# A change to a kernel

A Trainium2 kernel in raw Bass. Each change is traced through the code before it is run; then its result is given, and at the end why.

## The inputs

From the reference program:

~~~python
D_MODEL = 1024
BATCH = 1
SEQ = 512
DEPTH = 2
GRID_W = 64
CTX_LEN = 256
N_MIXERS = 2
N_FNET_LAYERS = (DEPTH + 1) // 2
N_RWKV_LAYERS = DEPTH // 2
N_VRES_LAYERS = N_RWKV_LAYERS - 1
FNET_GROUPS = 4
FNET_GROUP_DIM = D_MODEL // FNET_GROUPS
HEAD_SIZE = 64
N_HEADS = D_MODEL // HEAD_SIZE
D_DECAY_LORA = 64
D_AAA_LORA = 64
D_MV_LORA = 32
D_GATE_LORA = 128
N_DIRS = 2
N_EXPERTS = 16
D_EXPERT = 1024
CAPACITY_FACTOR = 2
NORM_EPS = 1e-6
LNX_EPS = 64e-5
HEAD_DIM = 64
N_GROUP_HEADS = 4
GROUP_WIDTH = N_GROUP_HEADS * HEAD_DIM
MIX_WIDTH = 4 * GROUP_WIDTH
MLA_Q_RANK = 256
MLA_KV_RANK = 128
MLA_NOPE = 64
MLA_ROPE = 32
MLA_V = 64
SWA_KV_HEADS = 2
SWA_WINDOW = 128
IDX_HEADS = 8
IDX_DIM = 32
DSA_TOPK = 256
FOX_HEADS = 4
D_FF = 4 * D_MODEL
ROPE_THETA = 10000.0
Q_BLOCK = 128
EPS = 1e-6
IN_WIDTH = sum(IN_SPLITS)
_drawn_inputs = setup_inputs
def setup_inputs(seed=0):
    out = dict(first_inputs(seed))
    for name, value in second_inputs(seed + 1).items():
        if name != "x":
            out[name + "_2"] = value
    return out
def setup_inputs(seed=0):
    import zlib
    import numpy as np
    out = dict(_drawn_inputs(seed))
    spreads = {}
    factors = {'ada_b': 3.033,
     'fnet_bo': 7.535,
     'rw_w1': 3.38,
     'rw_w2': 3.361,
     'rw_lnx_b': 8.0,
     'mla_q_norm_2': 8.0,
     'mla_kv_norm_2': 5.794,
     'swa_sinks_2': 8.0,
     'fox_b_f_2': 3.88}
    for name, (base, spread) in spreads.items():
        noise = np.random.default_rng([zlib.crc32(name.encode()), seed]).standard_normal(out[name].shape)
        drawn = base * np.exp(spread * noise) if base else spread * noise
        out[name] = __import__('jax').numpy.asarray(drawn.astype(out[name].dtype))
    for name, factor in factors.items():
        out[name] = (out[name] * factor).astype(out[name].dtype)
    return out
~~~

## The kernel

This version passes the check below. Parts that the changes do not touch are left out, as marked.

~~~python
import concourse.bass as bass
from concourse import mybir
from contextlib import ExitStack, contextmanager
import math
import numpy as np
D = 1024
KT = D // 128
NX, NC = 512, 256
NE = 16
CAPX, CAPC = 2 * NX // NE, 2 * NC // NE
FILL = CAPX + CAPC
HALF = 512
RING = 3
ADA_SLABS, FNET_SLABS, EXPERT_SLABS, RWKV_SLABS, LAYER_SLABS = 24, 4, 6, 10, 24
SLABS = ADA_SLABS + FNET_SLABS + 2 * NE * EXPERT_SLABS + RWKV_SLABS + 2 * LAYER_SLABS
WORK = 24 * 1024 + 256 + NX
LORA_SLAB = ADA_SLABS + FNET_SLABS + NE * EXPERT_SLABS + 7
CH, GC = 64, 4
# ... lines 19 to 41 left out
for _name, _w in [("cos64", 512), ("sin64", 512), ("cos32", 512), ("sin32", 512), ("rot64", 128), ("rot32", 128),
                  ("causal", 896), ("window", 896), ("upto", 896)]:
    TAB2[_name] = (_n, _n + _w)
# ... lines 45 to 52 stand in the diff
}
class Tally:
# ... lines 55 to 57 left out
    def at(self, more=0):
        v = self.n + more
# ... lines 60 to 65 stand in the diff
    def __init__(self, eng, K):
        self.eng, self.K = eng, K
        self.t = {k: Tally() for k in ("slab", "filled", "fed", "asked", "answered", "afilled", "masked", "weighted", "normalised")}
        self.bank, self.abank, self.width = 0, 0, 8
    def add(self, name):
        self.t[name].n += 1
        return 1
    def next(self, name):
        self.t[name].n += 1
        return self.t[name].at()
    def first_bank(self):
        self.bank = 0
        return self.t["filled"].at()
    def reuses(self):
        return self.bank >= self.width
    def reused(self):
        return self.t["filled"].at(1 - self.width)
    def next_bank(self):
        self.bank += 1
        return self.K.banks[(self.bank - 1) % self.width]
    def split_banks(self):
        self.bank, self.abank, self.width = 0, 0, 4
# ... lines 88 to 97 left out
        i, per = self.pair
# ... lines 99 to 104 left out
        for i, per in turn.loops:
# ... lines 106 to 111 left out
    def loop(self, name, turns):
        first = {k: t.n for k, t in self.t.items()}
        with self.eng.Fori(0, turns) as i:
            for k, t in self.t.items():
                t.loops.append((i, PER[name].get(k, 0)))
            yield i
            for k, t in self.t.items():
                t.loops.pop()
                got = t.n - first[k]
                if got and got != PER[name].get(k, 0):
                    self.K.wrong.add((name, k, got))
                if got:
                    t.n = first[k] + PER[name].get(k, 0) * turns
def build(nc, slabs_d, vecs_d, tabs1_d, tabs2_d, aux_d, x_d, ctx_d, out_d, spill_d):
# ... lines 126 to 130 left out
    with stack:
        def sb(name, shape):
            return stack.enter_context(nc.sbuf_tensor(name, shape, f32))
        def sem(name):
            return stack.enter_context(nc.semaphore(name))
        ring = [sb(f"ring{s}", [128, KT, HALF]) for s in range(RING)]
        resx, resc = sb("resx", [128, KT, NX]), sb("resc", [128, KT, NC])
        hx, hc = sb("hx", [128, KT, NX]), sb("hc", [128, KT, NC])
        vecs, tabs1 = sb("vecs_sb", [128, NVEC]), sb("tabs1_sb", [128, NTAB1])
        mod = sb("mod", [128, 2, 6, KT, 2])
        cell = sb("cell", [1, 1])[:, :]
        work = sb("work", [128, WORK])
# ... lines 143 to 148 stand in the diff
            wrong = set()
            banks = P
        K.ring = ring
        def vec(name):
            return vecs[:, VEC[name][0]:VEC[name][1]]
        def tab(name):
            return tabs1[:, TAB1[name][0]:TAB1[name][1]]
        def cut(whole, at, *shape):
            n = math.prod(shape)
            v = whole[:, at:at + n]
            if len(shape) == 2:
                v = v.rearrange("p (a b) -> p a b", a=shape[0])
            if len(shape) == 3:
                v = v.rearrange("p (a b c) -> p a b c", a=shape[0], b=shape[1])
            return v
        def flat(t):
            return t[:, :, :].rearrange("p a b -> p (a b)")
        ident, ones, headones = tab("ident"), tab("ones"), tab("headones")
# ... lines 167 to 181 left out
        htok = cut(work, 0, 6, D)
        o = 6 * D
        aff_wide, o = cut(work, o, 6, NE + 2), o + 6 * (NE + 2)
# ... lines 185 to 209 stand in the diff
        Vx, o = cut(work, o, KT, NX), o + KT * NX
# ... lines 211 to 218 left out
        NT, MT, QB, QK, BK, AM = ([] for _ in range(6))
# ... lines 220 to 242 left out
        T = MT
# ... lines 244 to 255 left out
        eye2 = tab("eye2")
# ... lines 257 to 322 left out
        PAIR_ACT += [(n_, d_, b_) for d_, b_, _ in UNITS for n_ in ("BK", "At")]
        PAIR_ACT += [("MV", d_, b_) for d_, b_, _ in UNITS]
        PAIR_ACT += [("T", d_, l_, b_) for l_ in range(1, 6) for d_, b_, _ in UNITS]
# ... lines 326 to 331 stand in the diff
        def _(sp):
            sp.dma_start(vecs[:, :], vecs_d).then_inc(tables_loaded, 16)
            sp.dma_start(tabs1[:, :], tabs1_d).then_inc(tables_loaded, 16)
            sp.dma_start(resx[:, :, :], x_d.rearrange("(k p) t -> p k t", p=128)).then_inc(tables_loaded, 16)
            sp.dma_start(resc[:, :, :], ctx_d.rearrange("(k p) t -> p k t", p=128)).then_inc(tables_loaded, 16)
            for s in range(RING):
                sp.dma_start(flat(ring[s]), slabs_d[s]).then_inc(slab_loaded[s], 16)
            rounds = SLABS // RING
            with sp.Fori(1, rounds) as i:
                for s in range(RING):
                    sp.wait_ge(slab_used, i * RING + (s - RING + 1))
                    sp.dma_start(flat(ring[s]), slabs_d[i * RING + s]).then_inc(slab_loaded[s], 16)
            for n in range(rounds * RING, SLABS):
                sp.wait_ge(slab_used, n - RING + 1)
                sp.dma_start(flat(ring[n % RING]), slabs_d[n]).then_inc(slab_loaded[n % RING], 16)
        @block.tensor
        def _(pe):
            me = Side(pe, K)
            t = me.t
            def mm(out, lhsT, rhs, k, n):
                return pe.matmul(out, lhsT, rhs, start=(k == 0), stop=(k == n - 1))
            def square_sums(parts):
                pe.wait_ge(fed, me.next("fed"))
                pe.wait_ge(drained, me.first_bank())
                for sq, n, w in parts:
                    if me.reuses():
                        pe.wait_ge(drained, me.reused())
# ... lines 359 to 424 left out
            for f in range(KT):
                g, half = f // 2, f % 2
                for seg, tiles in ((0, range(0, 4)), (1, range(4, 6))):
# ... lines 428 to 431 left out
                    for part in range(2):
                        for j, tt in enumerate(tiles):
                            at = g * 512 + part * 256 + half * 128
# ... lines 435 to 441 left out
            pe.drain().then_inc(slab_used, 2)
            pe.wait_ge(fed, me.next("fed"))
            pe.wait_ge(drained, me.first_bank())
            for _ in range(2):
                dense(None, [(hx, NX), (hc, NC)])
            def moe(l, ctx):
                tiles = 6 if ctx else 4
                S_ = CAPX + CAPC if ctx else CAPX
                W = NX + NC * ctx
                square_sums([(sqx, KT, NX)] + [(sqc, KT, NC)] * ctx)
                pe.wait_ge(fed, me.next("fed"))
                pe.wait_ge(drained, me.first_bank())
                def htile(k, tt):
                    return hx[:, k, tt * 128:(tt + 1) * 128] if tt < 4 else hc[:, k, (tt - 4) * 128:(tt - 3) * 128]
                if me.reuses():
                    pe.wait_ge(drained, me.reused())
# ... lines 458 to 470 left out
                if me.reuses():
                    pe.wait_ge(drained, me.reused())
                b = me.next_bank()
                for tt in range(tiles):
                    m = pe.transpose(b[:, tt * NE:(tt + 1) * NE], slot[0:NE, tt * 128:(tt + 1) * 128], ident[0:NE, 0:NE])
# ... lines 476 to 560 stand in the diff
            lora = me.next_slab()
            for j, what, mt, ns in W_MIX:
                segs = [(256, NX)] if what in "rg" else [(256, NX), (0, NC)]
                for half in range(ns):
                    if what in "wag":
                        w, first = lora, 128 * "wag".index(what)
                    else:
                        pe.wait_ge(slab_loaded[me.slot()], me.landed())
                        w, first = me.next_slab(), 0
                    pe.wait_ge(drained, me.first_bank())
# ... lines 571 to 581 left out
                    if what not in "wav":
                        pe.drain().then_inc(slab_used, 1)
            pe.wait_ge(slab_loaded[me.slot()], me.landed())
# ... lines 585 to 587 left out
            two = (slice(0, 64), slice(64, 128))
            def heads2(out, lhsT, rhs, k=0, n=1):
                for r in two:
# ... lines 591 to 599 stand in the diff
                for _ in range(n):
                    mm(K.banks[me.bank % me.width][:, :], headones, HG, 0, 1)
            def head_sums(x):
                pe.wait_ge(drained, me.reused())
                mm(me.next_bank()[:, :], headones, x, 0, 1).then_inc(filled, me.add("filled"))
            with me.loop("pair", KT) as i:
                me.pair = (i, {"dve": PER["pair"]["filled"], "act": PER["pair"]["afilled"]})
                pe.wait_ge(fed, me.next("fed"))
                pe.wait_ge(drained, me.first_bank())
                me.split_banks()
                for a, n in ((0, NC), (NC, NX)):
                    mm(me.next_bank()[:, 0:n], headones, ksq[:, a:a + n], 0, 1).then_inc(filled, me.add("filled"))
                for d in range(2):
                    rows = two[d]
# ... lines 614 to 776 left out
            with me.loop("layer", 2):
# ... lines 778 to 838 left out
                    mm(b[:, :], tab2(f"rot{d}"), tile(tl, j), 0, 1).then_inc(filled, me.add("filled"))
# ... lines 840 to 862 left out
                            mm(b[:, 0:k1 - k0], tile(qt, qj)[rows, q], tile(kt_, kj)[rows, k0:k1], 0, 1).then_inc(filled, me.add("filled"))
# ... lines 864 to 897 left out
                for half in range(2):
                    banks = [me.next_bank() for _ in range(4)]
                    for kg in range(4):
# ... lines 901 to 907 left out
                        pe.drain().then_inc(slab_used, 1)
            square_sums([(sq2, KT, NX)])
        @block.scalar
        def _(act):
            me = Side(act, K)
            t = me.t
            def root(x):
                act.wait_ge(asked, me.next("asked"))
                act.activation(x, x, ACT.Sqrt)
                act.drain().then_inc(answered, me.add("answered"))
            act.wait_ge(tables_loaded, 64)
            act.wait_ge(fed, 1)
            act.activation(cs[:, :, 0:2], vec("c").rearrange("p (k j) -> p k j", j=2), ACT.Silu)
            act.drain().then_inc(answered, me.add("answered"))
            root(rstd)
            def moe(l, ctx):
                tiles = 6 if ctx else 4
                S_ = CAPX + CAPC if ctx else CAPX
                root(rstd[:, 0:NX + NC * ctx])
# ... lines 927 to 940 stand in the diff
            act.dma_start(spill_d, rxf).then_inc(spilled, 16)
            for what, dst in (("w", HW), ("g", HG)):
                act.wait_ge(asked, me.next("asked"))
# ... lines 944 to 948 left out
                act.drain().then_inc(answered, me.add("answered"))
# ... lines 950 to 1034 left out
        def _(v):
            me = Side(v, K)
            t = me.t
            def pass_on():
                v.memset(cell, 0.0)
            def tt(out, a, b, op):
                v.tensor_tensor(out, a, b, op)
            def ts(out, a, s1, op0, s2=None, op1=None):
                if op1 is None:
                    v.tensor_scalar(out, a, s1, None, op0)
                else:
                    v.tensor_scalar(out, a, s1, s2, op0, op1)
            def stt(out, a, s, b, op0, op1):
                v.scalar_tensor_tensor(out, a, s, b, op0, op1)
            def bc(x, *shape):
                return x.to_broadcast(list(shape))
# ... lines 1051 to 1130 left out
            for f in range(KT):
                for res, h, n, j in (segx, segc):
                    v.wait_ge(filled, me.next("filled"))
                    b = me.next_bank()
                    ts(tmp[:, 0:n], b[:, 0:n], vec("fnet_bo")[:, f:f + 1], ALU.add, mod[:, 0, 2, f, j:j + 1], ALU.mult)
                    v.drain().then_inc(drained, 1)
                    tt(res[:, f, :], res[:, f, :], tmp[:, 0:n], ALU.add)
                    v.drain()
            def moe(l, ctx):
                tiles = 6 if ctx else 4
                S_ = CAPX + CAPC if ctx else CAPX
                W = NX + NC * ctx
                segs = [segx, segc] if ctx else [segx]
                norm(segs, [sqx, sqc], rstd, modulated(l, 1))
                v.drain().then_inc(fed, me.add("fed"))
                me.first_bank()
# ... lines 1147 to 1154 left out
                v.drain().then_inc(asked, me.add("asked"))
                v.wait_ge(answered, me.next("answered"))
# ... lines 1157 to 1179 left out
                for a, n, cap, first in ((0, NX, CAPX, 0.0), (NX, NC, CAPC, float(CAPX)))[:1 + ctx]:
                    part = left[0:NE, a:a + n]
# ... lines 1182 to 1199 left out
                v.drain().then_inc(drained, 1)
                v.memset(aff_wide[:, :, NE:NE + 2], 0.0)
# ... lines 1202 to 1293 stand in the diff
            hxg = hx[:, :, :].rearrange("p k (r c) -> p k r c", c=64)
# ... lines 1295 to 1771 left out
def shape_tables():
# ... lines 1773 to 1795 left out
        half = d // 2
# ... lines 1797 to 1822 left out
    first = np.zeros((128, 4096))
# ... lines 1824 to 1826 left out
def lay_out(i):
# ... lines 1828 to 1830 left out
    slabs = np.zeros((SLABS, 128, 4096), f)
    n = 0
    def add(w):
        nonlocal n
        k, cols = w.shape
        for c in range(0, cols, 512):
            part = w[:, c:c + 512]
# ... lines 1838 to 1851 stand in the diff
    n += 2
# ... lines 1853 to 1865 left out
    cols = [np.arange(e - s, e) for s, e in zip(sizes, ends)]
    (acq, ackv, akr, bq, bk, bv, cq, ck, cv, cqi, cki, cw, dq, dk, dv, df) = cols
    swap = np.concatenate([np.arange(64 * h, 64 * h + 64) for h in (0, 2, 1, 3)])
    order = np.concatenate([acq, ackv, bq[swap], bk, cq, ck, cqi, dq, dk, np.tile(akr, 4), np.tile(cki, 4), bv, cv, dv, cw, df])
# ... lines 1870 to 1916 left out
~~~

## The check

Each version is built for the chip and then run in the instruction-level simulator with its race detector on. The run must end, and the outputs must be finite and agree with the reference within bounds. A version can fail by a data race, a semaphore race, a deadlock, NaN or inf, wrong values, a read of memory that it has not written, or a refusal by the build. The simulator fills memory that was never written with NaN and refuses most reads of bytes that still belong to an earlier tile.

## Change 1, to the kernel above

~~~diff
--- before.py
+++ after.py
@@ -45,8 +45,8 @@
     _n += _w
 NTAB2 = _n
 PER = {
-    "expert_ctx": dict(slab=12, filled=32, fed=7, asked=4, answered=4),
-    "expert": dict(slab=12, filled=24, fed=7, asked=4, answered=4),
+    "expert_ctx": dict(slab=12, fed=1),
+    "expert": dict(slab=12, fed=1),
     "pair": dict(slab=0, filled=95, fed=27, asked=4, answered=4, afilled=62, masked=36),
     "layer": dict(slab=24, filled=271, fed=10, asked=22, answered=21, afilled=64, weighted=16, normalised=16),
     "ada": dict(slab=3, filled=3, fed=0, asked=0, answered=0),
@@ -60,6 +60,37 @@
         for i, per in self.loops:
             v = i * per + v
         return v
+EX_PE = {
+    True: ["xs0", "xs1", "xsc", "putx", "putc", "g0", "u0", "g1", "T0", "u1", "T1", "d0", "d1",
+           "sx0", "sx1", "sx2", "sx3", "sc0", "sx4", "sx5", "sx6", "sx7", "sc1"],
+    False: ["xs0", "xs1", "putx", "g0", "u0", "g1", "T0", "u1", "T1", "d0", "d1"] + [f"sx{_f}" for _f in range(8)],
+}
+EX_DVE = {
+    True: ["xs0", "xs1", "xsc", "putx", "putc", "hid0", "hid1", "ys0", "ys1",
+           "sx0", "sx1", "sx2", "sx3", "sc0", "sx4", "sx5", "sx6", "sx7", "sc1"],
+    False: ["xs0", "xs1", "putx", "hid0", "hid1", "ys0", "ys1"] + [f"sx{_f}" for _f in range(8)],
+}
+EX_ACT = ["g0", "g1", "T0", "T1"]
+EX_BANK = {
+    True: {
+        "xs0": (0, "dve", "sx3", 1), "xs1": (1, "dve", "sc0", 1), "xsc": (2, "dve", "sc0", 1),
+        "putx": (3, "dve", "sc1", 1), "putc": (4, "dve", "sx5", 1),
+        "g0x": (5, "dve", "sx6", 1), "g0c": (6, "dve", "sx7", 1), "u0x": (7, "dve", "sc1", 1), "u0c": (0, "dve", "xs0", 0),
+        "g1x": (1, "dve", "xs1", 0), "g1c": (2, "dve", "xsc", 0), "T0x": (3, "dve", "putx", 0), "T0c": (4, "dve", "putc", 0),
+        "u1x": (5, "act", "g0", 0), "u1c": (6, "act", "g0", 0), "d0x": (7, "dve", "hid0", 0), "d0c": (0, "dve", "hid0", 0),
+        "T1x": (1, "act", "g1", 0), "T1c": (2, "act", "g1", 0), "d1x": (3, "act", "T0", 0), "d1c": (4, "act", "T0", 0),
+        "sx0": (5, "dve", "hid1", 0), "sx1": (6, "dve", "hid1", 0), "sx2": (7, "dve", "ys0", 0), "sx3": (0, "dve", "ys0", 0),
+        "sc0a": (1, "act", "T1", 0), "sc0b": (2, "act", "T1", 0), "sx4": (3, "dve", "ys1", 0), "sx5": (4, "dve", "ys1", 0),
+        "sx6": (5, "dve", "sx0", 0), "sx7": (6, "dve", "sx1", 0), "sc1a": (7, "dve", "sx2", 0), "sc1b": (3, "dve", "sx4", 0),
+    },
+    False: {
+        "xs0": (0, "dve", "ys0", 1), "xs1": (1, "act", "T1", 1), "putx": (2, "dve", "ys1", 1),
+        "g0x": (3, "dve", "sx5", 1), "u0x": (4, "dve", "sx6", 1), "g1x": (5, "dve", "sx7", 1), "T0x": (6, "dve", "sx3", 1),
+        "u1x": (7, "dve", "sx4", 1), "d0x": (0, "dve", "xs0", 0), "T1x": (1, "dve", "xs1", 0), "d1x": (2, "dve", "putx", 0),
+        "sx0": (3, "act", "g0", 0), "sx1": (4, "dve", "hid0", 0), "sx2": (5, "act", "g1", 0), "sx3": (6, "act", "T0", 0),
+        "sx4": (7, "dve", "hid1", 0), "sx5": (3, "dve", "sx0", 0), "sx6": (4, "dve", "sx1", 0), "sx7": (5, "dve", "sx2", 0),
+    },
+}
 def place_in(order, name):
     return order.index(name) + 1
 class Side:
@@ -143,6 +174,7 @@
         P = [stack.enter_context(nc.psum_tensor(f"bank{i}", [128, 512], f32)) for i in range(8)]
         slab_loaded = [sem(f"slab_loaded{s}") for s in range(RING)]
         filled_act, drained_act, masked, spilled, pe_steps, weighted, normalised = (sem(n) for n in ("filled_act", "drained_act", "masked", "spilled", "pe_steps", "weighted", "normalised"))
+        ex_filled, ex_drained, ex_drained_act = (sem(n) for n in ("ex_filled", "ex_drained", "ex_drained_act"))
         slab_used, filled, drained, fed, mix_used = (sem(n) for n in ("slab_used", "filled", "drained", "fed", "mix_used"))
         asked, answered, tables_loaded, aux_loaded, stored = (sem(n) for n in ("asked", "answered", "tables_loaded", "aux_loaded", "stored"))
         class K:
@@ -185,25 +217,26 @@
         stok, o = cut(work, o, 6, NE + 2), o + 6 * (NE + 2)
         aff = aff_wide[:, :, 0:NE]
         amax, o = cut(work, o, 6), o + 6
-        affe, o = cut(work, o, 2, 6), o + 12
         affT, o = cut(work, o, 768), o + 768
         left, o = cut(work, o, 768), o + 768
         slot, o = cut(work, o, 768), o + 768
         top8, o = cut(work, o, 8), o + 8
         pickx, o = cut(work, o, 4, 2 * CAPX), o + 8 * CAPX
         pickc, o = cut(work, o, 2, 2 * CAPC), o + 4 * CAPC
-        xtok, o = cut(work, o, D), o + D
-        ctok, o = cut(work, o, D // 2), o + D // 2
-        eselx, o = cut(work, o, 2 * CAPX), o + 2 * CAPX
-        eselc, o = cut(work, o, 2 * CAPC), o + 2 * CAPC
-        xsT, o = [cut(work, o + j * KT * 96, KT, 96) for j in range(2)], o + 2 * KT * 96
-        hid, o = [cut(work, o + j * KT * 96, KT, 96) for j in range(2)], o + 2 * KT * 96
-        gact, o = cut(work, o, 4, 96), o + 4 * 96
+        wpickx, o = cut(work, o, 4, 2 * CAPX), o + 8 * CAPX
+        wpickc, o = cut(work, o, 2, 2 * CAPC), o + 4 * CAPC
+        xsTx, o = cut(work, o, KT, 2 * CAPX), o + KT * 2 * CAPX
+        xsTc, o = cut(work, o, KT, 2 * CAPC), o + KT * 2 * CAPC
+        gactx, o = cut(work, o, 2, HALF), o + 2 * HALF
+        gactc, o = cut(work, o, 2, HALF // 2), o + HALF
+        hidx, o = cut(work, o, HALF), o + HALF
+        hidc, o = cut(work, o, HALF // 2), o + HALF // 2
+        hidTx, o = cut(work, o, KT, 2 * CAPX), o + KT * 2 * CAPX
+        hidTc, o = cut(work, o, KT, 2 * CAPC), o + KT * 2 * CAPC
         putx, o = cut(work, o, NX), o + NX
         putc, o = cut(work, o, NC), o + NC
-        gate, o = cut(work, o, 2), o + 2
         ysx, o = cut(work, o, D), o + D
-        ysc, o = cut(work, o, D), o + D
+        ysc, o = cut(work, o, 2, HALF // 2), o + HALF
         ones768, o = cut(work, o, 768), o + 768
         Rx, o = cut(work, 0, KT + 1, NX), (KT + 1) * NX
         Kx, o = cut(work, o, KT, NX), o + KT * NX
@@ -326,6 +359,18 @@
         PAIR_ACT += [("WU", d_, b_) for d_, b_, _ in UNITS]
         def mask_no(d, l, b):
             return 6 * l + 3 * d + b + 1
+        def ex_count(order, l, i, name, first=0):
+            per = {c: len(order[c]) if isinstance(order, dict) else len(order) for c in (True, False)}
+            names = order[l == 0] if isinstance(order, dict) else order
+            return i * per[l == 0] + (first + (NE // 2 * per[True] if l else 0) + place_in(names, name))
+        def ex_pe(l, i, name):
+            return ex_count(EX_PE, l, i, name)
+        def ex_dve(l, i, name):
+            return ex_count(EX_DVE, l, i, name, len(EX_DVE[True]))
+        def ex_act(l, i, name):
+            return ex_count(EX_ACT, l, i, name)
+        def ex_bank(l, name):
+            return P[EX_BANK[l == 0][name][0]]
         W_MIX = [(1, "w", 1, 1), (4, "a", 1, 1), (5, "g", 1, 1), (0, "r", 4, 2), (2, "k", 4, 2), (3, "v", 4, 2)]
         block = stack.enter_context(nc.Block())
         @block.sync
@@ -476,85 +521,110 @@
                 m.then_inc(filled, me.add("filled"))
                 pe.wait_ge(fed, me.next("fed"))
                 pe.wait_ge(drained, me.first_bank())
-                def bank():
-                    pe.wait_ge(drained, me.reused())
-                    return me.next_bank()
                 def slab():
                     pe.wait_ge(slab_loaded[me.slot()], me.landed())
                     return me.next_slab()
-                with me.loop("expert_ctx" if ctx else "expert", NE // 2):
-                    for half in range(2):
-                        b = bank()
-                        for tt in range(4):
-                            m = mm(b[:, :], pickx[:, tt, :], htok[:, tt, half * 512:(half + 1) * 512], tt, 4)
-                        m.then_inc(filled, me.add("filled"))
-                    if ctx:
-                        b = bank()
+                with me.loop("expert_ctx" if ctx else "expert", NE // 2) as i:
+                    def bank(name):
+                        b, engine, step, before = EX_BANK[ctx][name]
+                        if engine == "dve":
+                            pe.wait_ge(ex_drained, ex_dve(l, i - before, step))
+                        else:
+                            pe.wait_ge(ex_drained_act, ex_act(l, i - before, step))
+                        return P[b]
+                    def rows_x(b, stationary, w, k):
+                        for j in range(2):
+                            m = mm(b[64 * j:64 * j + 64, :], stationary[:, k, 64 * j:64 * j + 64], w[:, 4 * j + k % 4, :], k, KT)
+                        return m
+                    def rows_c(b, stationary, w, k):
                         for half in range(2):
-                            for tt in range(2):
-                                m = mm(b[half * 64:half * 64 + 64, :], pickc[:, tt, :], htok[:, 4 + tt, half * 512:(half + 1) * 512], tt, 2)
-                        m.then_inc(filled, me.add("filled"))
-                    b = bank()
-                    for j in range(2):
-                        for tt in range(4):
-                            out = b[0:CAPX, j:j + 1] if ctx else b[j * CAPX:(j + 1) * CAPX, 0:1]
-                            m = mm(out, pickx[:, tt, j * CAPX:(j + 1) * CAPX], affe[:, j, tt:tt + 1], tt, 4)
+                            for j in range(2):
+                                s = 64 * half + 32 * j
+                                m = mm(b[s:s + 32, 0:256], stationary[:, k, 32 * j:32 * j + 32], w[:, 4 * j + k % 4, 256 * half:256 * half + 256], k, KT)
+                        return m
+                    def first_half(bx, bcx, sx, sc):
+                        w = slab()
+                        for k in range(4):
+                            m = rows_x(bx, sx, w, k)
                         if ctx:
-                            for tt in range(2):
-                                m = mm(b[CAPX:S_, j:j + 1], pickc[:, tt, j * CAPC:(j + 1) * CAPC], affe[:, j, 4 + tt:5 + tt], tt, 2)
-                    if ctx:
-                        m = mm(b[0:2 * CAPC, NC:2 * NC], eselc[0:NE, :], slot[0:NE, NX:W], 0, 1)
-                    m.then_inc(filled, me.add("filled"))
-                    mm(bank()[:, 0:NX], eselx[0:NE, :], slot[0:NE, 0:NX], 0, 1).then_inc(filled, me.add("filled"))
+                            for k in range(4):
+                                m = rows_c(bcx, sc, w, k)
+                        m.then_inc(slab_used, 1)
+                    def second_half(bx, bcx, sx, sc):
+                        w = slab()
+                        if ctx:
+                            for k in range(4, 8):
+                                rows_c(bcx, sc, w, k)
+                        for k in range(4, 8):
+                            m = rows_x(bx, sx, w, k)
+                        m.then_inc(ex_filled, 1)
+                    def turned(h):
+                        bx = bank(f"T{h}x")
+                        for q in range(4):
+                            m = mm(bx[:, q * 128:(q + 1) * 128], hidx[:, q * 128:(q + 1) * 128], ident, 0, 1)
+                        if ctx:
+                            bcx = bank(f"T{h}c")
+                            for q in range(2):
+                                m = mm(bcx[:, q * 128:(q + 1) * 128], hidc[:, q * 128:(q + 1) * 128], ident, 0, 1)
+                        m.then_inc(ex_filled, 1)
                     pe.wait_ge(fed, me.next("fed"))
                     for half in range(2):
-                        b = bank()
+                        b = bank(f"xs{half}")
                         for q in range(4):
-                            m = pe.transpose(b[:, q * 128:(q + 1) * 128], xtok[:, half * 512 + q * 128:half * 512 + (q + 1) * 128], ident)
-                        m.then_inc(filled, me.add("filled"))
+                            f = 4 * half + q
+                            for tt in range(4):
+                                m = mm(b[:, q * 128:(q + 1) * 128], htok[:, tt, f * 128:(f + 1) * 128], pickx[:, tt, :], tt, 4)
+                        m.then_inc(ex_filled, 1)
                     if ctx:
-                        b = bank()
-                        pe.sem_inc(pe_steps)
+                        b = bank("xsc")
                         for f in range(KT):
-                            if f == 4:
-                                pe.drain()
-                            rows = slice(f // 4 * 64, f // 4 * 64 + 64)
-                            m = pe.transpose(b[:, f * 64:(f + 1) * 64], ctok[rows, f % 4 * 128:(f % 4 + 1) * 128], ident[rows, rows])
-                        m.then_inc(filled, me.add("filled"))
-                    pe.wait_ge(fed, me.next("fed"))
-                    for j in range(2):
-                        for _ in range(4):
-                            w = slab()
-                            b = bank()
-                            for m4 in range(4):
-                                for k in range(KT):
-                                    m = mm(b[:, m4 * FILL:(m4 + 1) * FILL], w[:, k, m4 * 128:(m4 + 1) * 128], xsT[j][:, k, :], k, KT)
-                            m.then_inc(filled, me.add("filled"))
-                            pe.drain().then_inc(slab_used, 1)
-                    me.add("fed")
+                            for tt in range(2):
+                                m = mm(b[:, f * 64:(f + 1) * 64], htok[:, 4 + tt, f * 128:(f + 1) * 128], pickc[:, tt, :], tt, 2)
+                        m.then_inc(ex_filled, 1)
+                    b = bank("putx")
+                    for tt in range(4):
+                        m = mm(b[:, tt * 128:(tt + 1) * 128], wpickx[:, tt, :], ident, 0, 1)
+                    m.then_inc(ex_filled, 1)
+                    if ctx:
+                        b = bank("putc")
+                        for tt in range(2):
+                            for half in range(2):
+                                m = mm(b[64 * half:64 * half + 64, tt * 128:(tt + 1) * 128], wpickc[:, tt, :], ident, 0, 1)
+                        m.then_inc(ex_filled, 1)
+                    pe.wait_ge(ex_drained, ex_dve(l, i, "xsc" if ctx else "xs1"))
+                    for h in range(2):
+                        for what in "gu":
+                            if (what, h) == ("u", 1):
+                                pe.wait_ge(ex_drained, ex_dve(l, i, "hid0"))
+                                turned(0)
+                            bx = bank(f"{what}{h}x")
+                            bcx = bank(f"{what}{h}c") if ctx else None
+                            first_half(bx, bcx, xsTx, xsTc)
+                            second_half(bx, bcx, xsTx, xsTc)
+                    d0x, d0c = bank("d0x"), bank("d0c") if ctx else None
+                    pe.wait_ge(ex_drained_act, ex_act(l, i, "T0"))
+                    first_half(d0x, d0c, hidTx, hidTc)
+                    pe.wait_ge(ex_drained, ex_dve(l, i, "hid1"))
+                    turned(1)
+                    d1x, d1c = bank("d1x"), bank("d1c") if ctx else None
+                    first_half(d1x, d1c, hidTx, hidTc)
+                    pe.wait_ge(ex_drained_act, ex_act(l, i, "T1"))
+                    second_half(d0x, d0c, hidTx, hidTc)
+                    second_half(d1x, d1c, hidTx, hidTc)
+                    pe.wait_ge(ex_drained, ex_dve(l, i, "putc" if ctx else "putx"))
                     for half in range(2):
-                        for j in range(2):
-                            if half == 0:
-                                pe.wait_ge(fed, me.next("fed"))
-                            w = slab()
-                            if ctx or j == 0:
-                                b = bank()
-                            rows = slice(0, S_) if ctx else slice(j * CAPX, (j + 1) * CAPX)
-                            for k in range(KT):
-                                m = mm(b[rows, :], hid[j][:, k, 0:S_], w[:, k, :], k, KT)
-                            if ctx or j:
-                                m.then_inc(filled, me.add("filled"))
-                            pe.drain().then_inc(slab_used, 1)
-                    for half in range(2):
-                        pe.wait_ge(fed, me.next("fed"))
+                        pe.wait_ge(ex_drained, ex_dve(l, i, f"ys{half}"))
                         for f in range(4 * half, 4 * half + 4):
-                            mm(bank()[:, :], ysx[:, f * 128:(f + 1) * 128], putx, 0, 1).then_inc(filled, me.add("filled"))
-                            if ctx and f % 2:
-                                b = bank()
-                                for q in range(2):
-                                    m = mm(b[:, q * NC:(q + 1) * NC], ysc[0:2 * CAPC, (f - 1 + q) * 128:(f + q) * 128], putc[0:2 * CAPC, :], 0, 1)
-                                m.then_inc(filled, me.add("filled"))
-                pe.wait_ge(drained, me.first_bank())
+                            mm(bank(f"sx{f}")[:, :], ysx[:, f * 128:(f + 1) * 128], putx, 0, 1).then_inc(ex_filled, 1)
+                        if ctx:
+                            ba, bb = bank(f"sc{half}a"), bank(f"sc{half}b")
+                            for c in range(2):
+                                for q, b in ((0, ba), (1, bb)):
+                                    rows = slice(64 * q, 64 * q + 64)
+                                    m = mm(b[:, c * NC:(c + 1) * NC], ysc[rows, half, c * 128:(c + 1) * 128], putc[rows, :], 0, 1)
+                            m.then_inc(ex_filled, 1)
+                pe.wait_ge(ex_drained, ex_dve(l, NE // 2 - 1, "sc1" if ctx else "sx7"))
+                me.first_bank()
             moe(0, True)
             square_sums([(sqx, KT, NX), (sqc, KT, NC)])
             pe.wait_ge(slab_loaded[me.slot()], me.landed())
@@ -591,9 +661,7 @@
                     m = pe.matmul(out[r], lhsT[r], rhs[r], start=(k == 0), stop=(k == n - 1))
                 return m
             def turn2(out, in_):
-                lower, upper = two
-                pe.transpose(out[lower], in_[lower], eye2[lower])
-                return pe.matmul(out[upper], in_[upper], eye2[upper], start=True, stop=True)
+                return heads2(out, in_, eye2)
             def keep_warm(n):
                 if me.reuses():
                     pe.wait_ge(drained, me.reused())
@@ -927,14 +995,27 @@
                 act.wait_ge(asked, me.next("asked"))
                 act.activation(aff[:, 0:tiles, :], aff[:, 0:tiles, :], ACT.Exp)
                 act.drain().then_inc(answered, me.add("answered"))
-                me.first_bank()
-                with me.loop("expert_ctx" if ctx else "expert", NE // 2):
-                    me.bank += 8 if ctx else 6
-                    for _ in range(4):
-                        b, _ = me.next_bank(), me.next_bank()
-                        act.wait_ge(asked, me.next("asked"))
-                        act.activation(gact[:, :, 0:S_], b[:, 0:4 * FILL].rearrange("p (a b) -> p a b", a=4)[:, :, 0:S_], ACT.Silu)
-                        act.drain().then_inc(answered, me.add("answered"))
+                with me.loop("expert_ctx" if ctx else "expert", NE // 2) as i:
+                    def silu(h):
+                        bx = ex_bank(l, f"g{h}x")
+                        act.wait_ge(ex_filled, ex_pe(l, i, f"g{h}"))
+                        if ctx:
+                            act.activation(gactc[:, h, :], ex_bank(l, f"g{h}c")[:, 0:256], ACT.Silu).then_inc(slab_used, 1)
+                            act.activation(gactx[:, h, :], bx[:, :], ACT.Silu).then_inc(ex_drained_act, 1)
+                        else:
+                            act.activation(gactx[:, h, 0:256], bx[:, 0:256], ACT.Silu).then_inc(slab_used, 1)
+                            act.activation(gactx[:, h, 256:512], bx[:, 256:512], ACT.Silu).then_inc(ex_drained_act, 1)
+                    def turned(h):
+                        act.wait_ge(ex_filled, ex_pe(l, i, f"T{h}"))
+                        if ctx:
+                            act.activation(hidTc[:, 4 * h:4 * h + 4, :].rearrange("p (a c) n -> p c a n", a=2),
+                                           ex_bank(l, f"T{h}c")[:, 0:256].rearrange("p (c a n) -> p c a n", c=2, a=2), ACT.Copy)
+                        act.activation(hidTx[:, 4 * h:4 * h + 4, :], ex_bank(l, f"T{h}x")[:, :].rearrange("p (q n) -> p q n", q=4),
+                                       ACT.Copy).then_inc(ex_drained_act, 1)
+                    silu(0)
+                    silu(1)
+                    turned(0)
+                    turned(1)
             moe(0, True)
             root(rstd)
             act.wait_ge(asked, me.next("asked"))
@@ -1202,92 +1283,69 @@
                 v.memset(stok[:, :, NE:NE + 2], -1.0)
                 v.drain()
                 def picks(first):
-                    for j in range(2):
-                        tt(pickx[:, :, j * CAPX:(j + 1) * CAPX], bc(tab("iota_row")[:, 0:CAPX].unsqueeze(1), 128, 4, CAPX),
-                           bc(stok[:, 0:4, bass.ds(first + j, 1)], 128, 4, CAPX), ALU.is_equal)
-                        if ctx:
-                            tt(pickc[:, :, j * CAPC:(j + 1) * CAPC], bc(tab("iota_row")[:, CAPX:CAPX + CAPC].unsqueeze(1), 128, 2, CAPC),
-                               bc(stok[:, 4:6, bass.ds(first + j, 1)], 128, 2, CAPC), ALU.is_equal)
-                            v.tensor_copy(eselc[0:NE, j * CAPC:(j + 1) * CAPC], bc(ident[0:NE, bass.ds(first + j, 1)], NE, CAPC))
-                        v.tensor_copy(eselx[0:NE, j * CAPX:(j + 1) * CAPX], bc(ident[0:NE, bass.ds(first + j, 1)], NE, CAPX))
-                        v.tensor_copy(affe[:, j, 0:tiles].unsqueeze(2), aff_wide[:, 0:tiles, bass.ds(first + j, 1)])
+                    e2 = bass.ds(first, 2)
+                    v.tensor_tensor(pickx.rearrange("p t (j s) -> p t j s", j=2), bc(tab("iota_row")[:, 0:CAPX].unsqueeze(1).unsqueeze(1), 128, 4, 2, CAPX),
+                                    bc(stok[:, 0:4, e2].unsqueeze(3), 128, 4, 2, CAPX), ALU.is_equal)
+                    if ctx:
+                        v.tensor_tensor(pickc.rearrange("p t (j s) -> p t j s", j=2), bc(tab("iota_row")[:, CAPX:CAPX + CAPC].unsqueeze(1).unsqueeze(1), 128, 2, 2, CAPC),
+                                        bc(stok[:, 4:6, e2].unsqueeze(3), 128, 2, 2, CAPC), ALU.is_equal)
+                    v.drain()
+                    if ctx:
+                        v.tensor_tensor(wpickc.rearrange("p t (j s) -> p t j s", j=2), pickc.rearrange("p t (j s) -> p t j s", j=2),
+                                        bc(aff_wide[:, 4:6, e2].unsqueeze(3), 128, 2, 2, CAPC), ALU.mult)
+                    return v.tensor_tensor(wpickx.rearrange("p t (j s) -> p t j s", j=2), pickx.rearrange("p t (j s) -> p t j s", j=2),
+                                           bc(aff_wide[:, 0:4, e2].unsqueeze(3), 128, 4, 2, CAPX), ALU.mult)
+                if ctx:
+                    picks(0).then_inc(ex_drained, len(EX_DVE[True]))
                     v.drain().then_inc(fed, me.add("fed"))
-                if not ctx:
-                    for j in range(2):
-                        v.memset(xsT[j][:, :, CAPX:FILL], 0.0)
-                picks(0)
-                me.first_bank()
+                else:
+                    picks(0).then_inc(fed, me.add("fed"))
                 with me.loop("expert_ctx" if ctx else "expert", NE // 2) as e:
                     for half in range(2):
-                        v.wait_ge(filled, me.next("filled"))
-                        v.tensor_copy(xtok[:, half * 512:(half + 1) * 512], me.next_bank()[:, :])
-                        v.drain().then_inc(drained, 1)
+                        v.wait_ge(ex_filled, ex_pe(l, e, f"xs{half}"))
+                        v.tensor_copy(xsTx[:, 4 * half:4 * half + 4, :], ex_bank(l, f"xs{half}")[:, :].rearrange("p (q n) -> p q n", q=4)).then_inc(ex_drained, 1)
                     if ctx:
-                        v.wait_ge(filled, me.next("filled"))
-                        v.tensor_copy(ctok, me.next_bank()[:, :])
-                        v.drain().then_inc(drained, 1)
-                    v.drain().then_inc(fed, me.add("fed"))
-                    v.wait_ge(filled, me.next("filled"))
-                    b = me.next_bank()
+                        v.wait_ge(ex_filled, ex_pe(l, e, "xsc"))
+                        v.tensor_copy(xsTc, ex_bank(l, "xsc")[:, :].rearrange("p (f n) -> p f n", f=KT)).then_inc(ex_drained, 1)
+                    v.wait_ge(ex_filled, ex_pe(l, e, "putx"))
+                    v.tensor_copy(putx, ex_bank(l, "putx")[:, :]).then_inc(ex_drained, 1)
                     if ctx:
-                        v.tensor_copy(gate[0:S_, :], b[0:S_, 0:2])
-                        ts(putc[0:2 * CAPC, :], b[0:2 * CAPC, NC:2 * NC], tab("iota_col")[0:2 * CAPC, 1:2], ALU.is_equal)
-                    else:
-                        v.tensor_copy(gate[:, 0:1], b[:, 0:1])
-                    v.drain().then_inc(drained, 1)
-                    v.wait_ge(filled, me.next("filled"))
-                    ts(putx, me.next_bank()[:, 0:NX], tab("iota_col")[:, 0:1], ALU.is_equal)
-                    v.drain().then_inc(drained, 1)
+                        v.wait_ge(ex_filled, ex_pe(l, e, "putc"))
+                        v.tensor_copy(putc, ex_bank(l, "putc")[:, 0:NC]).then_inc(ex_drained, 1)
+                    picks(e * 2 + 2).then_inc(fed, me.add("fed"))
+                    for h in range(2):
+                        v.wait_ge(ex_filled, ex_pe(l, e, f"u{h}"))
+                        v.wait_ge(ex_drained_act, ex_act(l, e, f"g{h}"))
+                        bx = ex_bank(l, f"u{h}x")
+                        if ctx:
+                            v.tensor_tensor(hidc, gactc[:, h, :], ex_bank(l, f"u{h}c")[:, 0:256], ALU.mult).then_inc(slab_used, 1)
+                            v.tensor_tensor(hidx, gactx[:, h, :], bx[:, :], ALU.mult).then_inc(ex_drained, 1)
+                        else:
+                            v.tensor_tensor(hidx[:, 0:256], gactx[:, h, 0:256], bx[:, 0:256], ALU.mult).then_inc(slab_used, 1)
+                            v.tensor_tensor(hidx[:, 256:512], gactx[:, h, 256:512], bx[:, 256:512], ALU.mult).then_inc(ex_drained, 1)
                     for half in range(2):
-                        v.wait_ge(filled, me.next("filled"))
-                        b = me.next_bank()[:, :].rearrange("p (f s) -> p f s", f=4)
-                        for j in range(2):
-                            v.tensor_copy(xsT[j][:, 4 * half:4 * half + 4, 0:CAPX], b[:, :, j * CAPX:(j + 1) * CAPX])
-                        v.drain().then_inc(drained, 1)
-                    if ctx:
-                        v.wait_ge(filled, me.next("filled"))
-                        b = me.next_bank()[:, :].rearrange("p (f s) -> p f s", f=KT)
-                        for j in range(2):
-                            v.tensor_copy(xsT[j][:, :, CAPX:S_], b[:, :, j * CAPC:(j + 1) * CAPC])
-                        v.drain().then_inc(drained, 1)
-                    v.drain().then_inc(fed, me.add("fed"))
-                    picks(e * 2 + 2)
-                    for j in range(2):
-                        for half in range(2):
-                            v.wait_ge(filled, me.next("filled"))
-                            me.next_bank()
-                            v.wait_ge(filled, me.next("filled"))
-                            bu = me.next_bank()
-                            pass_on()
-                            v.drain().then_inc(asked, me.add("asked"))
-                            v.wait_ge(answered, me.next("answered"))
-                            tt(hid[j][:, 4 * half:4 * half + 4, 0:S_], gact[:, :, 0:S_], bu[:, 0:4 * FILL].rearrange("p (a b) -> p a b", a=4)[:, :, 0:S_], ALU.mult)
-                            v.drain().then_inc(drained, 2)
-                        v.drain().then_inc(fed, me.add("fed"))
+                        v.wait_ge(ex_filled, ex_pe(l, e, f"d{half}"))
+                        bx, at = ex_bank(l, f"d{half}x"), 512 * half
+                        if ctx:
+                            v.tensor_copy(ysc[:, half, :], ex_bank(l, f"d{half}c")[:, 0:256]).then_inc(slab_used, 1)
+                            v.tensor_copy(ysx[:, at:at + 512], bx[:, :]).then_inc(ex_drained, 1)
+                        else:
+                            v.tensor_copy(ysx[:, at:at + 256], bx[:, 0:256]).then_inc(slab_used, 1)
+                            v.tensor_copy(ysx[:, at + 256:at + 512], bx[:, 256:512]).then_inc(ex_drained, 1)
                     for half in range(2):
-                        cols = slice(half * 512, (half + 1) * 512)
-                        if not ctx:
-                            v.wait_ge(filled, me.next("filled"))
-                            ts(ysx[:, cols], me.next_bank()[:, :], gate[:, 0:1], ALU.mult)
-                            v.drain().then_inc(drained, 1)
-                        for j in range(2 * ctx):
-                            v.wait_ge(filled, me.next("filled"))
-                            b = me.next_bank()
-                            ts(ysx[j * CAPX:(j + 1) * CAPX, cols], b[0:CAPX, :], gate[0:CAPX, j:j + 1], ALU.mult)
-                            ts(ysc[j * CAPC:(j + 1) * CAPC, cols], b[CAPX:S_, :], gate[CAPX:S_, j:j + 1], ALU.mult)
-                            v.drain().then_inc(drained, 1)
-                        v.drain().then_inc(fed, me.add("fed"))
-                    for f in range(KT):
-                        v.wait_ge(filled, me.next("filled"))
-                        b = me.next_bank()
-                        stt(resx[:, f, :], b[:, :], mod[:, l, 5, f, 0:1], resx[:, f, :], ALU.mult, ALU.add)
-                        v.drain().then_inc(drained, 1)
-                        if ctx and f % 2:
-                            v.wait_ge(filled, me.next("filled"))
-                            b = me.next_bank()
+                        for f in range(4 * half, 4 * half + 4):
+                            v.wait_ge(ex_filled, ex_pe(l, e, f"sx{f}"))
+                            v.scalar_tensor_tensor(resx[:, f, :], ex_bank(l, f"sx{f}")[:, :], mod[:, l, 5, f, 0:1], resx[:, f, :], ALU.mult, ALU.add).then_inc(ex_drained, 1)
+                        if ctx:
+                            v.wait_ge(ex_filled, ex_pe(l, e, f"sc{half}"))
                             for q in range(2):
-                                stt(resc[:, f - 1 + q, :], b[:, q * NC:(q + 1) * NC], mod[:, l, 5, f - 1 + q, 1:2], resc[:, f - 1 + q, :], ALU.mult, ALU.add)
-                            v.drain().then_inc(drained, 1)
+                                b = ex_bank(l, f"sc{half}{'ab'[q]}")
+                                for c in range(2):
+                                    f = 4 * half + 2 * q + c
+                                    m = v.scalar_tensor_tensor(resc[:, f, :], b[:, c * NC:(c + 1) * NC], mod[:, l, 5, f, 1:2], resc[:, f, :], ALU.mult, ALU.add)
+                            m.then_inc(ex_drained, 1)
+                me.first_bank()
+                v.drain()
             moe(0, True)
             norm([segx, segc], [sqx, sqc], rstd, modulated(1, 0))
             v.drain()
@@ -1838,14 +1896,22 @@
             slabs[n].reshape(128, 8, 512)[:, 0:k // 128, 0:part.shape[1]] = part.reshape(k // 128, 128, -1).transpose(1, 0, 2)
             n += 1
     def moe(l):
+        nonlocal n
         for e in range(0, NE, 2):
-            for j in range(2):
-                for h in range(2):
-                    add(g["moe_wg"][l, e + j][:, 512 * h:512 * h + 512])
-                    add(g["moe_wu"][l, e + j][:, 512 * h:512 * h + 512])
+            def halves(w, h):
+                nonlocal n
+                for kk in range(2):
+                    for j in range(2):
+                        part = g[w][l, e + j][512 * kk:512 * kk + 512, 512 * h:512 * h + 512]
+                        slabs[n].reshape(128, 8, 512)[:, 4 * j:4 * j + 4, :] = part.reshape(4, 128, 512).transpose(1, 0, 2)
+                    n += 1
             for h in range(2):
-                for j in range(2):
-                    add(g["moe_wd"][l, e + j][:, 512 * h:512 * h + 512])
+                halves("moe_wg", h)
+                halves("moe_wu", h)
+            first = n
+            halves("moe_wd", 0)
+            halves("moe_wd", 1)
+            slabs[[first + 1, first + 2]] = slabs[[first + 2, first + 1]]
     for l in range(2):
         add(g["ada_w"][l])
     slabs[n], slabs[n + 1] = fnet1, fnet2
~~~

### Trace

1. Hunks in order.
- `PER`: the expert loops drop to `slab=12, fed=1`.
- New tables `EX_PE`, `EX_DVE`, `EX_ACT` and `EX_BANK` give step counts and fixed banks 0 to 7.
- New semaphores `ex_filled`, `ex_drained`, `ex_drained_act`.
- Work layout: `affe`, `xtok`, `ctok`, `eselx`, `eselc`, `xsT`, `hid`, `gact`, `gate` leave; `wpickx`, `wpickc`, `xsTx`, `xsTc`, `gactx`, `gactc`, `hidx`, `hidc`, `hidTx`, `hidTc` enter.
- Helpers `ex_count`, `ex_pe`, `ex_dve`, `ex_act`, `ex_bank`.
- PE expert loop rewritten, with one in-loop wait on `fed`; `slab_used` is incremented by PE on first halves only.
- `turn2` becomes two real matmuls.
- ACT loop: Silu and Copy out of PSUM, increments on `slab_used` and `ex_drained_act`.
- DVE loop: `picks` rewritten, new copies, increments on `fed`, `ex_drained`, `slab_used`.
- Host slabs: each expert pair's weights cut by contraction halves, two slabs swapped.

2. Bank counts. `ex_count` for l=0, DVE, gives 19*i + 19 + place. The prelude `picks(0).then_inc(ex_drained, len(EX_DVE[True]))` supplies 19. On trip 0, `xs0` waits for `sx3` of trip -1: place 13, so -19 + 19 + 13 = 13, at most 19. It is met. On trip 1 the same wait is 32, the real `sx3` of trip 0. For l=1, trip 0, `xs0` waits for `ys0` of trip -1: -15 + 19 + 152 + 6 = 162, below the 171 reached after layer 0. The trip -1 values cause no stop.

3. ACT counts. l=0, trip i: 4*i + place. `T0` on trip 0 is 3, matching the order `silu(0)`, `silu(1)`, `turned(0)`, `turned(1)`. l=1 starts at 32, which is 8 trips of 4. The PE order `g0,u0,g1,T0,u1,T1,d0,d1` matches `EX_PE`: `turned(0)` comes before u1, and `turned(1)` comes before both `second_half` calls for d. These counts agree.

4. Picks. `bass.ds(first, 2)` with `picks(e * 2 + 2)`, e=7, reads columns 16 and 17. `aff_wide` and `stok` are `NE + 2` = 18 wide and both tails are memset. In bounds and written. `pickx` is drained before `wpickx` reads it.

5. Operands. `rows_x` writes 64 rows at partition 0 or 64, `rows_c` 32 rows at 0, 32, 64, 96. Those are legal column tiles on the TensorE page. Each column group of a bank is opened by k == 0 for its rows, and the `rows_c` groups for the two column halves lie in different quadrants, so one `first_mm` does not clear another's bits. That closes the accumulation question.

6. `fed`, before the loop. Does the old passing code fix how many increments PE has consumed when it enters the loop? Old DVE loop increments per trip: after xtok 1, after xsT 1, inside `picks` 1, two for hid, two for ys, total 7. Old PE: two waits, then `me.add("fed")` for the picks one, then two hid waits and two ys waits, total 7. So old PE's first in-loop wait must be the xtok increment. That needs PE's prelude count to include the increment from `picks(0)`. One fewer would let the xtok transposes run early, one more would hang. Call that count F after `picks(0)`.

7. The prelude after the change. DVE: for ctx, `picks(0).then_inc(ex_drained, ...)` then `v.drain().then_inc(fed, me.add("fed"))`, one `fed`. Without ctx, `picks(0).then_inc(fed, me.add("fed"))`, one `fed`. The old `picks(0)` also gave one. PE: the unchanged context line after `m.then_inc(filled, me.add("filled"))` is still `pe.wait_ge(fed, me.next("fed"))`, ahead of `pe.wait_ge(drained, me.first_bank())`. So PE enters the loop with n = F, and the semaphore stands at F. The left-out prelude lines are unchanged, so the equality of step 6 carries over.

8. The loop, trip 0. PE's first instruction in the body is `pe.wait_ge(fed, me.next("fed"))`. `next` raises n to F+1 and `at()` adds i*1, so it waits for F+1 at i=0. Who supplies F+1? The only `fed` increment in the DVE body is `picks(e * 2 + 2).then_inc(fed, me.add("fed"))`. Before it on the same queue stand `v.wait_ge(ex_filled, ex_pe(l, e, "xs0"))`, then xs1, xsc, putx and putc. At l=0, e=0 the first needs `ex_filled` >= 1.

9. Can `ex_filled` reach 1 otherwise? All of its increments are on PE and all come after the `fed` wait: the first is on the last matmul of `xs0`. ACT increments `ex_drained_act` and `slab_used` only, and itself waits on `ex_filled` for g0, value 6. SP increments only its load semaphores and waits on `slab_used`. No other printed line supplies `fed` while DVE stands at xs0. PE waits for F+1, DVE waits for `ex_filled` 1: a closed cycle on every schedule.

10. Does the end count hide an error in this reading? After 8 trips both sides stand at F+8, so the `wrong` check finds `fed=1` on both and stays quiet. The totals agree but the phase is one ahead: trip i needs F+i, the picks made before that trip, and the code asks for F+i+1. On a middle trip, i=4, PE would want F+5, which DVE gives only after xs0 of trip 4. The phase error is the same on every trip.

11. `slab_used`, briefly. PE now increments for first halves and ACT or DVE for second halves, with PE's u0 first-half increment unordered against ACT's g0 increment. Either can supply the second count that SP awaits. PE's matmuls complete in order, so slab reuse is safe in data, yet different increments can meet one wait. This place lies beyond the stop in step 9 and is not reached.

12. Weighing. The phase error in `fed` is certain and met on the first trip of `moe(0, True)`. The mixed `slab_used` increments would come later and only possibly be flagged. The forecast is that PE and DVE stop on each other at the first expert pair.

Verdict before the run: it deadlocks (chance of passing: 8 in 100).

### Result

The version deadlocked.

~~~text
DeadlockException: Deadlock detected!
simulate(): machine quiescent with 9 timeline(s) still parked — deadlock:
  Core 0: DVE waits for PE, PE waits for DVE.
  The program has branches, so an instruction said to be still to come may never run.
  Core 0: DVE is stuck at I-8437 (TensorCopy, kernel.py:1306): ex_filled (Sem110) is 0 and must be >= 1. PE I-860 (Matmult, kernel.py:397) would add 1, but comes 16 instructions after I-12822, where PE is stuck; 41 more instructions would add to it.
  Core 0: PE is stuck at I-12822 (FusedRegOps, just before kernel.py:397): fed (Sem116) is 11 and must be >= 12. DVE I-8478 (TensorTensor, kernel.py:1296) would add 1, but comes 17 instructions after I-8437, where DVE is stuck; 121 more instructions would add to it.
  Core 0: PL is stuck at I-12517 (TensorTensor, kernel.py:1817): drained (Sem115) is 106 and must be >= 156. DVE I-8567 (Drain, just before kernel.py:1127) would add 1, but comes 65 instructions after I-8437, where DVE is stuck; 436 more instructions would add to it.
  Core 0: ACT is stuck at I-7020 (Activation, kernel.py:1003): ex_filled (Sem110) is 0 and must be >= 6. PE I-860 (Matmult, kernel.py:397) would add 1, but comes 16 instructions after I-12822, where PE is stuck; 41 more instructions would add to it.
  Core
~~~

## Trying a fix

Steps 8 to 10 found it: PE asks `fed` for 12 at 11, and DVE, whose `picks(e * 2 + 2)` would supply it, stands at `ex_filled` 0 of 1. The wait belongs at the end of the trip, where it guards the next trip's picks and keeps the totals.

~~~diff
--- before.py
+++ after.py
@@ -568,5 +568,4 @@
                                 m = mm(bcx[:, q * 128:(q + 1) * 128], hidc[:, q * 128:(q + 1) * 128], ident, 0, 1)
                         m.then_inc(ex_filled, 1)
-                    pe.wait_ge(fed, me.next("fed"))
                     for half in range(2):
                         b = bank(f"xs{half}")
@@ -624,4 +623,5 @@
                                     m = mm(b[:, c * NC:(c + 1) * NC], ysc[rows, half, c * 128:(c + 1) * 128], putc[rows, :], 0, 1)
                             m.then_inc(ex_filled, 1)
+                    pe.wait_ge(fed, me.next("fed"))
                 pe.wait_ge(ex_drained, ex_dve(l, NE // 2 - 1, "sc1" if ctx else "sx7"))
                 me.first_bank()
~~~

The wait before the loop covers `picks(0)`; the moved wait at trip i asks for the picks that DVE issues before `hid0` of that trip, so it can always be met, and `fed=1` still balances. The weak point is `slab_used`: ACT's increment for g0 and PE's for u0's first half are unordered, so SP's wait may be flagged as a semaphore race, which the deadlock hid. Chance of passing: 42 in 100.

The patched version failed with a semaphore race.

~~~text
SemaphoreRace: PE (I-1003) increments semaphore 113:slab_used from 30 to 31 and is not ordered after SP (I-12818)'s wait for it >= 30, which can be met by Activation (I-7020) (incremented it to 30) and also by this update: on hardware the wait may pass after either.
~~~

### A second try, on top of the first

The first fault is gone: PE passes the picks wait, and a second fault that the deadlock hid now shows. Before `moe(0, True)`, `slab_used` stands at 28. PE's first half of g0 makes it 29. ACT's Silu (I-7020) then makes it 30, while PE goes on to u0 without waiting for ACT, and its first half (I-1003) makes it 31. SP (I-12818) waits for 30, which either increment can supply, and PE's is ordered after neither the wait nor ACT's increment. The change's `.then_inc(slab_used, 1)` on ACT set this off; the same suffix on DVE's `u` and `d` readers is the same slip. A repair that keeps `slab_used` counting all twelve slabs of a trip has to order all twelve increments. PE alone reads the slabs, so a PE drain after `second_half` counts them there, without stalling PE on ACT or DVE.

~~~diff
--- before.py
+++ after.py
@@ -559,4 +559,5 @@
                             m = rows_x(bx, sx, w, k)
                         m.then_inc(ex_filled, 1)
+                        pe.drain().then_inc(slab_used, 1)
                     def turned(h):
                         bx = bank(f"T{h}x")
@@ -1001,8 +1002,8 @@
                         act.wait_ge(ex_filled, ex_pe(l, i, f"g{h}"))
                         if ctx:
-                            act.activation(gactc[:, h, :], ex_bank(l, f"g{h}c")[:, 0:256], ACT.Silu).then_inc(slab_used, 1)
+                            act.activation(gactc[:, h, :], ex_bank(l, f"g{h}c")[:, 0:256], ACT.Silu)
                             act.activation(gactx[:, h, :], bx[:, :], ACT.Silu).then_inc(ex_drained_act, 1)
                         else:
-                            act.activation(gactx[:, h, 0:256], bx[:, 0:256], ACT.Silu).then_inc(slab_used, 1)
+                            act.activation(gactx[:, h, 0:256], bx[:, 0:256], ACT.Silu)
                             act.activation(gactx[:, h, 256:512], bx[:, 256:512], ACT.Silu).then_inc(ex_drained_act, 1)
                     def turned(h):
@@ -1319,8 +1320,8 @@
                         bx = ex_bank(l, f"u{h}x")
                         if ctx:
-                            v.tensor_tensor(hidc, gactc[:, h, :], ex_bank(l, f"u{h}c")[:, 0:256], ALU.mult).then_inc(slab_used, 1)
+                            v.tensor_tensor(hidc, gactc[:, h, :], ex_bank(l, f"u{h}c")[:, 0:256], ALU.mult)
                             v.tensor_tensor(hidx, gactx[:, h, :], bx[:, :], ALU.mult).then_inc(ex_drained, 1)
                         else:
-                            v.tensor_tensor(hidx[:, 0:256], gactx[:, h, 0:256], bx[:, 0:256], ALU.mult).then_inc(slab_used, 1)
+                            v.tensor_tensor(hidx[:, 0:256], gactx[:, h, 0:256], bx[:, 0:256], ALU.mult)
                             v.tensor_tensor(hidx[:, 256:512], gactx[:, h, 256:512], bx[:, 256:512], ALU.mult).then_inc(ex_drained, 1)
                     for half in range(2):
@@ -1328,8 +1329,8 @@
                         bx, at = ex_bank(l, f"d{half}x"), 512 * half
                         if ctx:
-                            v.tensor_copy(ysc[:, half, :], ex_bank(l, f"d{half}c")[:, 0:256]).then_inc(slab_used, 1)
+                            v.tensor_copy(ysc[:, half, :], ex_bank(l, f"d{half}c")[:, 0:256])
                             v.tensor_copy(ysx[:, at:at + 512], bx[:, :]).then_inc(ex_drained, 1)
                         else:
-                            v.tensor_copy(ysx[:, at:at + 256], bx[:, 0:256]).then_inc(slab_used, 1)
+                            v.tensor_copy(ysx[:, at:at + 256], bx[:, 0:256])
                             v.tensor_copy(ysx[:, at + 256:at + 512], bx[:, 256:512]).then_inc(ex_drained, 1)
                     for half in range(2):
~~~

All `slab_used` increments of a trip now come from PE in slab order, six on first halves and six on drains, still twelve, so SP's waits have one possible supplier each. No new wait is added, and each moved increment stands on PE directly after `second_half`, so no new cycle arises. What stays open is the untested rest: ACT and DVE pairs where only the second instruction carries an increment, bank reuse across trips, and the values that the new slab order yields. Chance of passing: 70 in 100.

The patched version passed the check.

The check passed, so both faults are gone from this run; the patched version was not run on a chip. The moved `fed` wait cures the deadlock. The drains after `second_half` put the slab counts in one order, but more strictly than needed: PE must empty six times a trip, where the change had no drain on PE in the expert loop. The second try was wrong to call the increments on DVE's `d` readers the same slip. DVE makes both in its own order and after the trip's ten others, and PE waits for `ys0` and `ys1` before the next trip's slabs. Only the increments on ACT's `g` readers and DVE's `u` readers were unordered against PE's, so the `d` readers could have kept theirs. Left to tidy are the split reads without context, such as `gactx[:, h, 0:256]`, which no longer need two instructions.

## Why change 1 failed

A wait in a loop has to ask for an increment whose supplier does not wait, directly or through another engine, for work that the waiting engine issues after that wait. Here `next` raises the tally before `at()` adds the loop term. Before the change DVE signalled `fed` ahead of each of PE's in-loop waits, first after the `xtok` copies.

The second rule is that of counting waits: an increment left uncounted, of the same size as the counted ones, is safe only when it is ordered after the wait, or after the increments that the wait counted. Before the change the expert loop counted `slab_used` only by PE drains, which kept one order. The mixed counts broke that order. The slab's bytes were still safe, as step 11 says: each increment, whoever made it, came after PE's matmuls on that slab, and PE's matmuls complete in order. So the second repair makes the counts obey the rule that the check enforces; it does not save data that was at risk.

A chip would hang as well on the first fault (not run): the two semaphore waits form a closed cycle, and the Trainium skill's page on debugging hangs names unsatisfiable waits as a cause.

The trace in hindsight. Steps 8 and 9 decided it. Steps 6 and 7 inferred the prelude count F across left-out lines from the old loop's seven increments; the message bears out F = 11.

Step 11 saw the second fault before any run: the first try's run met it on the first trip of `moe(0, True)`, as a semaphore race. Step 12 weighed it rightly as the later of the two, though only as a possible flag.

To carry over. When a loop's several handshakes are cut to one that is signalled inside the body for the following trip, work out the wait's value on trip 0 and find who supplies it. Matching totals after the loop do not show a wait that is one trip ahead. Where several engines increment one counted semaphore, check also, for each wait, that every increment it does not count is ordered after the wait or after the increments that it counts.
